# A change to a kernel

A Trainium2 kernel in raw Bass. Each change is traced through the code before it is run; then its result is given, and at the end why.

## The inputs

From the reference program:

~~~python
D_MODEL = 1024
BATCH = 1
SEQ = 256
DEPTH = 2
GRID_W = 64
CTX_LEN = 256
HEAD_DIM = 64
N_Q_HEADS = 8
N_KV_HEADS = 2
Q_PER_KV = N_Q_HEADS // N_KV_HEADS
ATTN_WIDTH = N_Q_HEADS * HEAD_DIM
KV_WIDTH = N_KV_HEADS * HEAD_DIM
N_FOURIER_GROUPS = 8
FOURIER_GROUP_DIM = 64
FOURIER_WIDTH = N_FOURIER_GROUPS * FOURIER_GROUP_DIM
MIX_WIDTH = ATTN_WIDTH + FOURIER_WIDTH
IN_WIDTH = ATTN_WIDTH + 2 * KV_WIDTH + FOURIER_WIDTH
WINDOW = 128
BLOCK = 128
FFN_HIDDEN = -(-8 * D_MODEL // (3 * 256)) * 256
ROPE_THETA = 10000.0
ROPE_PAIRS_PER_AXIS = HEAD_DIM // 4
RMS_EPS = 1e-6
N_MOD = 6
NEG_INF = -1e30
CHUNK = 64
D_RWKV = D_MODEL // 2
RWKV_HEAD = 64
RWKV_HEADS = D_RWKV // RWKV_HEAD
LORA_W = 64
LORA_A = 64
LORA_V = 32
LORA_G = 160
RWKV_GN_EPS = 64e-5
D_MLSTM = D_MODEL // 2
MLSTM_HEADS = 4
MLSTM_HEAD = D_MLSTM // MLSTM_HEADS
CONV_W = 4
MLSTM_NORM_EPS = 1e-5
D_FF = ((8 * D_MODEL // 3 + 255) // 256) * 256
NORM_EPS = 1e-6
HALF = 0.5
N_GATE = 2 * D_MODEL
def setup_inputs(seed=0):
    out = dict(first_inputs(seed))
    for name, value in second_inputs(seed + 1).items():
        if name != "x":
            out[name + "_2"] = value
    return out
def setup_inputs(seed=0):
    import zlib
    import numpy as np
    out = dict(_drawn_inputs(seed))
    spreads = {}
    factors = {'sink': 8.0,
     'rw_w_up_2': 4.106,
     'rw_a0_2': 3.311,
     'rw_k_k_2': 4.796,
     'rw_k_a_2': 2.863,
     'rw_gn_w_2': 3.502,
     'rw_gn_b_2': 7.171,
     'vres_bias_2': 62.32,
     'ml_conv_b_2': 8.0,
     'ml_i_bias_2': 64.0,
     'ml_norm_w_2': 3.248,
     'vres_down_2': 8.0,
     'vres_up_2': 8.0,
     'ffn2_norm_2': 3.263}
    for name, (base, spread) in spreads.items():
        noise = np.random.default_rng([zlib.crc32(name.encode()), seed]).standard_normal(out[name].shape)
        drawn = base * np.exp(spread * noise) if base else spread * noise
        out[name] = __import__('jax').numpy.asarray(drawn.astype(out[name].dtype))
    for name, factor in factors.items():
        out[name] = (out[name] * factor).astype(out[name].dtype)
    return out
~~~

## The kernel

This version passes the check below. Parts that the changes do not touch are left out, as marked.

~~~python
from contextlib import ExitStack
import numpy as np
import concourse.bass as bass
from concourse import mybir
F32 = mybir.dt.float32
F32R = mybir.dt.float32r
ALU = mybir.AluOpType
ACT = mybir.ActivationFunctionType
AX_X = mybir.AxisListType.X
P = 128
D = 1024
T = 256
KD = D // P
LAYERS = 2
# ... lines 15 to 17 left out
HD = 64
# ... lines 19 to 26 left out
MIXED = MISC + 1
T_VECTOR = MIXED + 2
XG2, IROW, FROW, VROW = 0, 32, 64, 96
A_ADA = 0
# ... lines 31 to 37 stand in the diff
PROJ1, OUT1 = 5, 4
B1_LAYER = PROJ1 + OUT1 + FT
A_B1.append(A_B1[0] + B1_LAYER)
PROJ2, BR2, OUT2 = 24, 4, 4
# ... lines 42 to 45 left out
PIECES = 4
# ... lines 47 to 54 left out
LEVELS = [2, 4, 8, 16, 32]
# ... lines 56 to 70 left out
def constants():
# ... lines 72 to 85 left out
    norm = 1.0 / np.sqrt(T * HD)
# ... lines 87 to 92 left out
    c1 = dict(cos=np.cos(ang).T[pair], sin=np.sin(ang).T[pair], rot=rot, dft=dft, chc=chc, chs=-chs,
# ... lines 94 to 114 left out
        for which in range(2):
            fold[strip * STRIP + which, which] = 1.0
    c2 = dict(ident=np.eye(P), twice=2.0 * np.eye(P), fold=fold, ones=np.ones((P, P)), headones=two, headsum=headsum.reshape(P, -1),
# ... lines 118 to 122 left out
              one=np.ones((P, 1)), **{f"lev{m}": block(m) for m in LEVELS}, **{"self": self_})
# ... lines 124 to 131 left out
def program(nc, wa, wd, c1_in, c2_in, vec_in, small_in, four_in, x_in, ctx_in, out):
    with ExitStack() as ctx:
        def sb(name, *shape, dtype=F32):
            return ctx.enter_context(nc.sbuf_tensor(name, [P, *shape], dtype))
        def sem(name):
            return ctx.enter_context(nc.semaphore(name))
# ... lines 138 to 140 left out
        nsq = sb("nsq", KD, T)
        nrt = sb("nrt", T)
        nst = sb("nst", 4)
        warm = sb("warm", 32)
# ... lines 145 to 157 left out
        with nc.sbuf_tensor("work", [P, WORK], F32) as work:
# ... lines 159 to 164 left out
        def const(name):
            return c2[:, C2[name][0]:C2[name][1]]
# ... lines 167 to 181 left out
        h2 = place(KD, 2 * T)
# ... lines 183 to 193 left out
        early = work[:, 0:ADA_EARLY * 2 * KD * P].rearrange("p (g a b c) -> p g a b c", a=2, b=KD, c=P)
        fu = place(QT, 2 * T)
        hn = work[:, top[0] - KD * T:top[0]].rearrange("p (a b) -> p a b", b=T)
        xc = place(KD, T)
# ... lines 198 to 202 left out
        c1 = place(C1_N)
        wfour = place(LAYERS * QT, P)
# ... lines 205 to 233 left out
        ya, yb = gg, bhc
        inv_norm = tmp[0:8, 3, :]
        umix = work[:, 6 * QT * T:8 * QT * T].rearrange("p (a b) -> p a b", b=T)
        a_loaded = [sem("a_loaded0"), sem("a_loaded1")]
# ... lines 238 to 245 stand in the diff
        norm_sq, norm_sum, norm_part, norm_tok, norm_rt, norm_rstd, norm_all, norm_scaled, norm_out = (
            sem(n) for n in ("norm_sq", "norm_sum", "norm_part", "norm_tok", "norm_rt", "norm_rstd", "norm_all",
                             "norm_scaled", "norm_out"))
        proj_ready, proj_free = sem("proj_ready"), sem("proj_free")
        hi_a, hi_d, v_ready, hh_ready, hl_ready = (
            sem(n) for n in ("hi_a", "hi_d", "v_ready", "hh_ready", "hl_ready"))
        dn_bank = sem("dn_bank")
        gu_done, dn_done, sg_ready, hid_mul, hid_rounded, hid_ready, ffn_out = (
            sem(n) for n in ("gu_done", "dn_done", "sg_ready", "hid_mul", "hid_rounded", "hid_ready", "ffn_out"))
        resid = sem("resid")
        rope_rot, rope_sin, rope_cos, rope_out = (sem(n) for n in ("rope_rot", "rope_sin", "rope_cos", "rope_out"))
        fo_dft, fo_fu, fo_ch, fo_fm, fo_w, fo_out = (
            sem(n) for n in ("fo_dft", "fo_fu", "fo_ch", "fo_fm", "fo_w", "fo_out"))
        at_sc, at_win, at_mx, at_nm, at_exp, at_snk, at_den, at_rd, at_pn, at_tr, at_pt, at_pv, at_o = (
            sem(f"at_{n}") for n in ("sc", "win", "mx", "nm", "exp", "snk", "den", "rd", "pn", "tr", "pt", "pv", "o"))
        z_zero, kab, z_diff = sem("z_zero"), sem("kab"), sem("z_diff")
        rw_v, rw_a, rw_p, vres_v, vres_a, vres_p, lev_v, lev_a, lev_p, lev_g, ch_v, ch_a, ch_p = (
            sem(n) for n in ("rw_v", "rw_a", "rw_p", "vres_v", "vres_a", "vres_p", "lev_v", "lev_a", "lev_p", "lev_g",
                             "ch_v", "ch_a", "ch_p"))
        ml_v, ml_a, ml_p = (sem(n) for n in ("ml_v", "ml_a", "ml_p"))
        mh_arg, mh_s, mh_em, mh_nd, mh_am, mh_pm, mh_ee, mh_ems, mh_dn, mh_abs, mh_rc, mh_h = (
            sem(f"mh_{n}") for n in ("arg", "s", "em", "nd", "am", "pm", "ee", "ems", "dn", "abs", "rc", "h"))
        t_hi_ready, t_half, t_even, t_done, t_free = (
            sem(n) for n in ("t_hi_ready", "t_half", "t_even", "t_done", "t_free"))
        br_ready, br_part, br_free = (sem(n) for n in ("br_ready", "br_part", "br_free"))
# ... lines 271 to 285 left out
        n_id = {}
        order = []
        for l in range(LAYERS):
            order += [("pre_mix", l, 0), ("pre_mix", l, 1)]
# ... lines 290 to 296 left out
        n_two, onto_id = {}, {}
        for i, key in enumerate(order):
            n_id[key] = i
            if key[0] == "pre_mix":
                n_two[key] = len(n_two)
            if key[0] in ("post_mix", "post_ffn"):
                onto_id[key] = len(onto_id)
# ... lines 304 to 310 stand in the diff
            ada_from[name] = n
            n += count
        assert n == LAYERS * NMOD // 2 and ada_from["M00"] >= NMOD // 2 and ada_from["B1"] >= NMOD // 2 + ADA_FIRST
        def ada_stage(name):
            return (f"ada{name}", A_ADA + ada_from[name], dict(ada_parts)[name], None)
        stages = [ada_stage("0")]
        for l in range(LAYERS):
            stages += [ada_stage(f"B{l}"), (f"proj1{l}", A_B1[l], PROJ1, None), ada_stage(f"L{l}")]
# ... lines 319 to 330 left out
            n += count
        tile0, first0, n, m = {}, {}, 0, 0
        for name, count in [(f"{s}1{l}", t) for l in range(LAYERS) for s, t in (("proj", 10), ("out", KD))]:
            tile0[name], first0[name] = n, m
# ... lines 335 to 341 stand in the diff
        def ada_chunk(g):
            name = [m for m, _ in ada_parts if ada_from[m] <= g][-1]
            return chunk0[f"ada{name}"] + g - ada_from[name]
        def early_chunk(g):
# ... lines 346 to 352 stand in the diff
            elif value > 0:
                eng.wait_ge(semaphore, value)
        def norm_bank(key):
            return 6 + n_id[key] % 2
        def rstd_of(key):
            return ps[:, norm_bank(key), T:2 * T]
# ... lines 359 to 368 left out
        def shift_of(l, part, which):
            return lambda k: mod[:, l * NMOD + part * KD + k, which:which + 1]
        def gain_of(l, i, which):
            return lambda k: gain[:, l, i, k, which:which + 1]
        def token_cols(l, which):
            return slice(which * T, which * T + T)
        block = ctx.enter_context(nc.Block())
        @block.sync
        def _(sp):
            def load_a(c, slot, src, wait=True):
                if wait:
                    sp.wait_ge(a_used, c - 1)
                sp.dma_start(ring_a[:, slot].rearrange("p a b c -> p (a b c)"), src).then_inc(a_loaded[slot], 16)
            def load_d(d, slot, src, wait=True):
                if wait:
                    sp.wait_ge(d_used, d - 1)
                sp.dma_start(ring_d[:, slot].rearrange("p a b -> p (a b)"), src).then_inc(d_loaded[slot], 16)
            for name, first, count, call in stages:
                c0 = chunk0[name]
                if call is None:
                    i = 0
                    if c0 == 0:
                        load_a(0, 0, wa[first], wait=False)
                        load_a(1, 1, wa[first + 1], wait=False)
                        for g in range(ADA_EARLY):
                            sp.dma_start(early[:, g].rearrange("p a b c -> p (a b c)"),
                                         wa[A_ADA + ada_from["early"] + g]).then_inc(early_loaded[g], 16)
# ... lines 396 to 420 left out
            sp.wait_ge(norm_out, n_id[("final", 0, 0)] + 1)
            sp.dma_start(out, nsq[:, :, :]).then_inc(out_stored, 16)
            sp.wait_ge(out_stored, 16)
        @block.gpsimd
        def _(pool):
            def rest_h(key):
                sid = split_id[key]
                for k in range(KD):
                    pool.wait_ge(hh_ready, sid * KD + k + 1)
                    nc.gpsimd.tensor_tensor(h_lo[:, k, :], nsq[:, k, :], h_hi[:, k, :].bitcast(F32), ALU.subtract)\
                        .then_inc(hl_ready if k < KD - 1 else norm_out, 1)
            for l, which in ((0, 0), (0, 1), (1, 0)):
                rest_h(("pre_ffn", l, which))
            pool.wait_ge(norm_out, n_id[("post_ffn", 1, 0)] + 1)
            pool.wait_ge(fo_out, 3 * QT)
            nc.gpsimd.memset(z[:, :, 0:1], 0.0).then_inc(z_zero, 1)
            for l in range(LAYERS):
                if l:
                    pool.wait_ge(rw_p, RP.at("lg", l - 1))
                pool.dma_start(small, small_in[l]).then_inc(small_loaded, 16)
                def rest_t(t, i=None):
                    n, c = l * NT2 + t, chunk0[f"proj2{l}"] + t // 2
                    wait(pool, t_hi_ready, n + 1, i, 4)
                    for part in range(2):
                        k = slice(part * KD // 2, (part + 1) * KD // 2)
# ... lines 446 to 451 left out
                with pool.Fori(0, (NT2 - T_VECTOR) // 4) as i:
                    for u in range(4):
                        rest_t(T_VECTOR + u, i)
                for t in range(NT2 - (NT2 - T_VECTOR) % 4, NT2):
                    rest_t(t)
                rest_h(("ffn2", l, 0))
        @block.scalar
# ... lines 459 to 466 stand in the diff
                                 ACT.Silu).then_inc(cs_ready, 1)
            def norm(key, src, call=None, ready=None, onto=None, first=None, also=None, summed=None):
                n = n_id[key]
                nc.scalar.activation(warm[:, n:n + 1], const("one"), ACT.Sqrt)
                if call is not None:
                    round_a(call, 0)
                if first is not None:
                    first()
                for i in range(PIECES):
                    k = slice(i * KD // PIECES, (i + 1) * KD // PIECES)
                    if ready is not None:
                        act.wait_ge(resid, PIECES * ready + i + 1)
                    if onto is not None and i < PIECES - 1:
                        act.wait_ge(onto_part, (PIECES - 1) * onto_id[onto] + i + 1)
                    elif onto is not None:
                        act.wait_ge(norm_out, n_id[onto] + 1)
                    if summed is None:
                        nc.scalar.activation(nsq[:, k, :], src[:, k, :], ACT.Square).then_inc(norm_sq, 1)
                        continue
                    if i < PIECES - 1:
                        act.wait_ge(dn_bank, (summed - 3) * (PIECES - 1) + i + 1)
                    else:
                        act.wait_ge(dn_done, (summed + 1) * FT)
                    nc.scalar.activation(nsq[:, k, :], ps[:, i, :].rearrange("p (a t) -> p a t", t=T), ACT.Square,
# ... lines 491 to 498 stand in the diff
                nc.scalar.activation(nst[:, 0:2], ps[:, norm_bank(key), T:T + 2], ACT.Sqrt, bias=const("eps_rms"),
                                     scale=1.0 / D).then_inc(norm_rt, 1)
            def round_a(call, f, i=None):
                c, t = chunk0[f"ffn{call}"] + f, call * FT + f
                n = 16 * (c // 2 + 1)
                act.wait_ge(a_loaded[c % 2], n if i is None else i * 16 + n)
# ... lines 505 to 507 left out
            def round_d(call, f, i=None):
                d = call * FT + f
                n = 16 * (d // 2 + 1)
                act.wait_ge(d_loaded[d % 2], n if i is None else i * 16 + n)
                wait(act, dn_done, d - 1, i)
                nc.scalar.copy(d_hi[:, f % 2], ring_d[:, d % 2]).then_inc(hi_d, 1)
            def round_h(sid, modulated=None):
                for k in range(KD):
                    act.wait_ge(v_ready, sid * KD + k + 1)
                    if modulated is None:
                        nc.scalar.copy(h_hi[:, k, :], nsq[:, k, :]).then_inc(hh_ready, 1)
                    else:
                        gains, shift = modulated
# ... lines 521 to 542 left out
            def tile_ready(stage, i):
                if i % 2:
                    act.wait_ge(a_used, chunk0[stage] + i // 2 + 1)
                else:
                    act.wait_ge(proj_ready, first0[stage] + i // 2 + 1)
            def empty(stage, i, dst, cols=slice(0, T)):
                tile_ready(stage, i)
                src = ps[:, 4 + (tile0[stage] + i) % 2, cols]
                if len(dst.shape) == 3:
                    src = src.rearrange("p (a b) -> p a b", b=P)
                nc.scalar.copy(dst, src).then_inc(proj_free, 1)
            def fourier(call, l, which):
# ... lines 555 to 560 left out
                for j in range(QT):
                    act.wait_ge(fo_w, call * QT + j + 1)
                    nc.scalar.copy(mixin[:, QT + j, token_cols(l, which)], ps[:, j, T:2 * T]).then_inc(fo_out, 1)
            def attention(call, l, which):
                n_keys = 2 * T if which == 0 else T
                def exps(w, kv):
# ... lines 567 to 570 left out
                    nc.scalar.activation(probs[:, kv, 0:n_keys], ps[:, kv, 0:n_keys], ACT.Exp, scale=HD ** -0.5,
                                         bias=tiny[:, kv, 1:2], accum_out=tiny[:, kv, 2:3]).then_inc(at_exp, 1)
                def sinks(w, kv):
                    h = kv * 4 + w % 4
                    nc.scalar.activation(tiny[:, kv, 3:4], vcol("sink", l * 8 + h), ACT.Exp,
                                         bias=tiny[:, kv, 1:2]).then_inc(at_snk, 1)
# ... lines 577 to 588 left out
                for w in range(PAIRS + 2):
                    if w < PAIRS:
# ... lines 591 to 594 left out
                    if 1 <= w <= PAIRS:
# ... lines 596 to 599 left out
                    for g in ada_steps(l, which, w):
                        ada(g)
            def ada(g):
                u = g % 2
                if early_chunk(g) is not None:
                    act.wait_ge(ada_early, early_chunk(g) + 1)
# ... lines 606 to 634 stand in the diff
                nc.scalar.copy(raw[:, 0, 0:T], ps[:, bank, 0:T])
                nc.scalar.copy(kall[:, T:2 * T], ps[:, bank, T:2 * T]).then_inc(proj_free, 1)
                for j in range(QT):
                    empty(stage, 1 + j, raw[:, 1 + j, 0:n_q], slice(0, n_q))
                empty(stage, 1 + QT, v_tok, slice(0, 2 * T))
                for j in range(QT):
                    empty(stage, 2 + QT + j, u_tok[:, 0:n_blk, j * P:(j + 1) * P], slice(0, n_blk * P))
# ... lines 642 to 646 left out
                for j in range(KD):
                    empty(f"out1{l}", j, mix[:, j, 0:n_q], slice(0, n_q))
                for which in ([0, 1] if l == 0 else [0]):
                    act.wait_ge(proj_free, tile0[f"out1{l}"] + KD)
                    norm(("post_mix", l, which), mix[:, :, token_cols(l, which)])
# ... lines 652 to 654 left out
                    norm(("pre_ffn", l, which), x[:, :, :] if which == 0 else xc, call, onto=("post_mix", l, which),
                         also=lambda: ada(g1))
# ... lines 657 to 661 left out
            for l in range(LAYERS):
# ... lines 663 to 680 left out
                def empty_t(t, i=None):
                    wait(act, t_done, l * NT2 + t + 1, i, 4)
                    to = z[:, t, 1:T + 1] if i is None else z[:, bass.ds(i * 4 + t, 1), 1:T + 1]
                    src = ps[:, 4 + t % 2, 0:T]
# ... lines 685 to 714 left out
                for j in range(QT):
                    ins = nc.scalar.activation(lw[:, j, :], ps[:, j // 2, j % 2 * T:j % 2 * T + T], ACT.Sigmoid,
                                               bias=vcol(f"w0{l}", j))
                ins.then_inc(rw_a, 1)
                act.wait_ge(rw_p, RP.at("la", l))
                for j in range(QT):
                    ins = nc.scalar.activation(aa[:, j, :], ps[:, 2 + j // 2, j % 2 * T:j % 2 * T + T], ACT.Sigmoid,
                                               bias=vcol(f"a0{l}", j))
# ... lines 723 to 728 left out
                if l:
                    act.wait_ge(vres_p, 1)
                    for j in range(QT):
                        ins = nc.scalar.activation(vg[:, j, :], ps[:, j // 2, j % 2 * T:j % 2 * T + T], ACT.Sigmoid,
                                                   bias=vcol("vbias1", j))
# ... lines 734 to 737 left out
                nc.scalar.activation(tmp[0:8, 3, :], ps[0:8, 2, 0:T], ACT.Sqrt).then_inc(rw_a, 1)
# ... lines 739 to 741 left out
                nc.scalar.activation(e2, lcum, ACT.Exp, scale=-1.0).then_inc(rw_a, 1)
                def to_tokens(dst, banks):
                    src = ps[:, banks:banks + 2, :].rearrange("p b (u c) -> p (b u) c", c=P)
# ... lines 745 to 759 left out
                nc.scalar.activation(row_m, ps[0:4, 6, T:2 * T], ACT.Abs, bias=vcol(f"fb{l}", 0)[0:4]).then_inc(ml_a, 1)
                act.wait_ge(ml_a, MA.at("ab", l))
                nc.scalar.activation(row_m, row_m, ACT.Exp, scale=-1.0).then_inc(ml_a, 1)
                act.wait_ge(ml_a, MA.at("ex", l))
                nc.scalar.activation(row_m, row_m, ACT.Ln, bias=const("one")[0:4]).then_inc(ml_a, 1)
                empty_values(MV + 2)
                act.wait_ge(ml_v, MVS.at("c3", l))
                nc.scalar.activation(nsq[:, :, :], nsq[:, :, :], ACT.Silu).then_inc(ml_a, 1)
# ... lines 768 to 780 left out
                nc.scalar.activation(hN, hc, ACT.Square).then_inc(ml_a, 1)
                empty_gate(gates_at("mean", 1)[0])
                act.wait_ge(ml_p, MP.at("var", l))
                nc.scalar.activation(yb, ps[:, 2:4, :].rearrange("p a (b t) -> p (a b) t", t=T), ACT.Sqrt,
                                     bias=const("eps_ml"), scale=1.0 / P).then_inc(ml_a, 1)
# ... lines 786 to 804 left out
                nc.scalar.activation(small_y[:, 4, :], small_y[:, 3, :], ACT.Sqrt, bias=const("eps_gn"),
                                     scale=1.0 / HD).then_inc(rw_a, 1)
                act.wait_ge(rw_p, RP.at("yT", l))
                src = ps[0:64, 0:4, :].rearrange("p b (u c) -> p (b u) c", c=P)
# ... lines 809 to 818 left out
        def _(dve):
            nc.vector.memset(cs[:, :, :], 0.0).then_inc(cs_zero, 1)
            dve.wait_ge(vec_loaded, 16)
# ... lines 822 to 828 left out
            def ada(g, i=None):
                u, at = g % 2, g * 2
                dve.wait_ge(ada_turned, g + 1 if i is None else i * 2 + (g + 1))
                to = slice(at, at + 2) if i is None else bass.ds(i * 4 + at, 2)
                bias = slice(b0 + at, b0 + at + 2) if i is None else bass.ds(i * 4 + (b0 + at), 2)
                nc.vector.tensor_tensor(
                    mod[:, to, :], ps[:, 4 + u, T:T + 4].rearrange("p (a b) -> p a b", b=2),
                    vec[:, bias][:, :, None].to_broadcast([P, 2, 2]), ALU.add).then_inc(ada_free, 1)
            def gains(done, chunks, which):
                dve.wait_ge(ada_free, chunks)
                parts = [(1, "pre_mix", 1.0), (2, "post_mix", 0.0), (4, "pre_ffn", 1.0), (5, "post_ffn", 0.0)]
                for l, i in which:
                    part, name, plus = parts[i]
                    v0, v1 = V[f"{name}{l}"]
                    ins = nc.vector.scalar_tensor_tensor(
                        gain[:, l, i], mod[:, l * NMOD + part * KD:l * NMOD + (part + 1) * KD, :], plus,
# ... lines 845 to 858 stand in the diff
                                                          ALU.mult, ALU.mult)
                if onto is not None:
                    m, step = onto_id[key], KD // PIECES
                    for i in range(PIECES + 1):
                        if i < PIECES:
                            for k in range(i * step, (i + 1) * step):
                                ins = scale(k)
                            ins.then_inc(onto_scaled, 1)
                        if i:
                            ks = slice((i - 1) * step, i * step)
                            dve.wait_ge(onto_scaled, PIECES * m + i)
                            nc.vector.tensor_tensor(onto[:, ks, :], onto[:, ks, :], dst[:, ks, :], ALU.add)\
                                .then_inc(onto_part if i < PIECES else norm_out, 1)
                    return
                for k in range(KD):
                    ins = scale(k)
                    if shifted:
                        ins.then_inc(norm_scaled, 1)
                if not shifted:
                    ins.then_inc(norm_out, 1)
            def rest_a(call, f, i=None):
                c, t = chunk0[f"ffn{call}"] + f, call * FT + f
                for part in range(2):
                    n = 2 * t + part + 1
                    dve.wait_ge(hi_a, n if i is None else i * 4 + n)
# ... lines 884 to 888 left out
                wait(dve, hi_d, d + 1, i)
                nc.vector.tensor_tensor(d_lo[:, f % 2], ring_d[:, d % 2], d_hi[:, f % 2].bitcast(F32), ALU.subtract)\
                    .then_inc(d_used, 1)
            def norm_split(key, src, call=None, gains=None):
# ... lines 893 to 900 stand in the diff
                        ins = nc.vector.tensor_tensor(hn[:, k, :], src[:, k, :], rstd_of(key), ALU.mult)
                    else:
                        ins = nc.vector.scalar_tensor_tensor(nsq[:, k, :], src[:, k, :], gains(k), rstd_of(key),
                                                             ALU.mult, ALU.mult)
# ... lines 905 to 930 left out
            def attention(call, l, which):
# ... lines 932 to 948 left out
                def normalise(w, kv):
# ... lines 950 to 955 left out
                    nc.vector.reciprocal(tiny[:, r, 5:6], tiny[:, r, 4:5]).then_inc(at_rd, 1)
# ... lines 957 to 961 left out
                for w in range(PAIRS + 1):
                    if w < PAIRS:
# ... lines 964 to 967 left out
                    chunks = [g - 1 for g in ada_steps(l, which, w) if g > ada_from[f"L{l}"]]
                    for g in chunks[:1]:
                        ada(g)
                    if w < PAIRS:
                        normalise(w, 0)
                        normalise(w, 1)
                    for g in chunks[1:]:
# ... lines 975 to 995 stand in the diff
                rot = ps[:, 0:3, :].rearrange("p a (b t) -> p (a b) t", t=T)[:, 0:5, :]
                nc.vector.tensor_tensor(rtmp, rot, sin, ALU.mult).then_inc(rope_sin, 1)
                nc.vector.tensor_tensor(raw[:, :, 0:T], raw[:, :, 0:T], cos, ALU.mult).then_inc(rope_cos, 1)
                dve.wait_ge(rope_sin, l + 1)
# ... lines 1000 to 1005 left out
                ada(ada_from[f"M{l}0"] - 1)
                gains(2 * l + 2, ada_from[f"M{l}0"], [(0, 1), (0, 2), (0, 3)] if l == 0 else [(1, 1), (1, 2)])
                for which in ([0, 1] if l == 0 else [0]):
                    res = x[:, :, :] if which == 0 else xc
                    mixed = mix[:, :, token_cols(l, which)]
                    norm(("post_mix", l, which), mixed, gain_of(l, 1, which), hn, onto=res)
                    dve.wait_ge(norm_out, n_id[("post_mix", l, which)] + 1)
                    g0, g1 = fill(f"M{l}{which}")
# ... lines 1014 to 1025 left out
                    for i in range(PIECES):
                        k = slice(i * KD // PIECES, (i + 1) * KD // PIECES)
                        dve.wait_ge(norm_sq, PIECES * n_id[post] + i + 1)
# ... lines 1029 to 1036 left out
            def half_to_x(key):
                for b in range(PIECES):
                    dve.wait_ge(norm_sq, PIECES * n_id[key] + b + 1)
# ... lines 1040 to 1043 left out
            dve.wait_ge(norm_out, n_id[("post_ffn", 1, 0)] + 1)
            for l in range(LAYERS):
# ... lines 1046 to 1058 left out
                dve.wait_ge(resid, PIECES * (3 * l + 1))
# ... lines 1060 to 1112 left out
                nc.vector.reciprocal(inv_norm, tmp[0:8, 3, :]).then_inc(rw_v, 1)
# ... lines 1114 to 1192 left out
                for h in range(5):
# ... lines 1194 to 1206 left out
                    if h >= 1:
# ... lines 1208 to 1216 left out
                        nc.vector.reciprocal(dn[:, o, :], dn[:, o, :]).then_inc(mh_rc, 1)
# ... lines 1218 to 1223 left out
                def standardise(j):
                    nc.vector.reciprocal(yb[:, j, :], yb[:, j, :]).then_inc(ml_v, 1)
# ... lines 1226 to 1285 left out
                nc.vector.reciprocal(stat(5), stat(4)).then_inc(rw_v, 1)
# ... lines 1287 to 1315 left out
                dve.wait_ge(resid, PIECES * (3 * l + 2))
# ... lines 1317 to 1319 left out
                dve.wait_ge(resid, PIECES * (3 * l + 3))
            norm(("final", 0, 0), x, lambda k: vcol("final", k), nsq)
        @block.tensor
        def _(pe):
            ones, ident = const("ones"), const("ident")
            def chunk_here(c, slot, i=None):
                n = 16 * (c // 2 + 1)
                pe.wait_ge(a_loaded[slot], n if i is None else i * 16 + n)
            pe.wait_ge(cs_ready, 1)
            def ada(g, halfway=None):
                u, n = g % 2, early_chunk(g)
                if n is not None:
                    pe.wait_ge(early_loaded[n], 16)
                    tiles, done = early[:, n], ada_early
                else:
                    c = ada_chunk(g)
                    chunk_here(c, c % 2)
                    tiles, done = ring_a[:, c % 2], a_used
                if g >= 2:
                    pe.wait_ge(ada_free, g - 1)
                for k in range(KD):
                    strip = slice(k % STRIPS * STRIP, (k % STRIPS + 1) * STRIP)
                    mm = nc.tensor.matmul(ps[strip, 4 + u, 0:T].rearrange("p (a b) -> p a b", b=P), cs[:, k, :],
                                          tiles[:, :, k, :], start=(k < STRIPS), stop=(k >= KD - STRIPS),
                                          tile_position=(0, strip.start))
                mm.then_inc(done, 1)
                if halfway is not None:
                    ada_turn(halfway)
# ... lines 1348 to 1354 left out
            def norm_sums(key):
                n, bank = n_id[key], norm_bank(key)
                if n:
                    pe.wait_ge(norm_rstd, n)
                for k in range(KD):
                    strip = slice(k % STRIPS * STRIP, (k % STRIPS + 1) * STRIP)
                    pe.wait_ge(norm_sq, PIECES * n + k * PIECES // KD + 1)
                    mm = nc.tensor.matmul(ps[strip, bank, 0:T], ones[:, 0:STRIP], nsq[:, k, :], start=(k < STRIPS),
                                          stop=(k >= KD - STRIPS), tile_position=(0, strip.start))
                mm.then_inc(norm_sum, 1)
            def norm_tokens(key):
                n, bank = n_id[key], norm_bank(key)
                pe.wait_ge(norm_part, n + 1)
                for b in range(2):
                    mm = nc.tensor.matmul(ps[:, bank, T + b:T + b + 1], nrt[:, b * P:(b + 1) * P],
                                          const("fold")[:, 0:1], start=True, stop=True)
                mm.then_inc(norm_tok, 1)
            def norm_spread(key):
                n, bank = n_id[key], norm_bank(key)
                pe.wait_ge(norm_rstd, n + 1)
                for b in range(2):
                    mm = nc.tensor.matmul(ps[:, bank, T + b * P:T + (b + 1) * P],
                                          nst[:, 2 + b:3 + b].to_broadcast([P, P]), ident, start=True, stop=True)
                mm.then_inc(norm_all, 1)
            def norm(key):
                norm_sums(key)
                norm_tokens(key)
                norm_spread(key)
# ... lines 1383 to 1387 left out
            def split_here(key, k):
                if k < KD - 1:
                    pe.wait_ge(hl_ready, split_id[key] * (KD - 1) + k + 1)
                else:
                    pe.wait_ge(norm_out, n_id[key] + 1)
            def ffn(call, key):
# ... lines 1394 to 1420 left out
                if call >= 3:
                    pe.wait_ge(norm_out, n_id[("post_ffn", 1, 0)] + 1)
                    pe.wait_ge(resid, PIECES * (3 * ((call - 3) // 2) + (call - 3) % 2 * 2))
                    for n in range(KD):
                        nc.tensor.matmul(ps[:, n // 2, n % 2 * T:n % 2 * T + T], const("twice"), x[:, n, :],
# ... lines 1426 to 1429 left out
                with pe.Fori(0, (FT - 2) // 2) as i:
                    for u in range(2):
                        gate_up(2 + u, i)
                        down(1 + u, i)
# ... lines 1434 to 1446 stand in the diff
            def project_tokens(stage, i, h, blocks):
                p, slot = tile0[stage] + i, (chunk0[stage] + i // 2) % 2
                if i % 2 == 0:
                    chunk_here(chunk0[stage] + i // 2, slot)
# ... lines 1451 to 1456 left out
                tile_done(mm, stage, i)
# ... lines 1458 to 1480 left out
            def attention(call, l, which):
# ... lines 1482 to 1504 left out
                def values(w):
# ... lines 1506 to 1509 left out
                    for b in range(nb):
                        for kv in range(2):
                            half = slice(kv * HD, kv * HD + HD)
# ... lines 1513 to 1517 left out
                for w in range(PAIRS + 1):
                    if w:
                        turn(w - 1)
                    for g in ada_steps(l, which, w):
                        ada(g)
                        if g > ada_from[f"L{l}"]:
                            ada_turn(g - 1)
                    if w + 1 < PAIRS:
                        scores(w + 1)
                    if w:
                        values(w - 1)
            ada(0)
# ... lines 1530 to 1542 stand in the diff
                    norm(("pre_mix", l, 0))
                    norm(("pre_mix", l, 1))
                    pe.wait_ge(hid_mul, 2 * FT)
                for g in fill(f"B{l}"):
# ... lines 1547 to 1558 stand in the diff
                        project_tokens(stage, i, h2, 4 if i == QT + 1 else n_q // P)
                    if i == 6:
                        pe.wait_ge(proj_free, tile0[stage] + 5)
                        pe.wait_ge(const_loaded, 32)
# ... lines 1563 to 1570 left out
                ada_turn(ada_from[f"M{l}0"] - 1)
                pe.wait_ge(ada_free, ada_from[f"M{l}0"])
                pe.wait_ge(at_o, fcall * 8)
                for i in range(KD):
                    project(f"out1{l}", i, mixin, slice(0, n_q))
# ... lines 1576 to 1593 left out
            for l in range(LAYERS):
# ... lines 1595 to 1616 left out
                def value_tiles(t):
# ... lines 1618 to 1621 left out
                    for b in range(2):
                        for k in range(KD):
                            cols = slice(b * P, (b + 1) * P)
# ... lines 1625 to 1638 left out
                pe.wait_ge(small_loaded, 16 * (l + 1))
                half = lambda j: slice(j % 2 * T, j % 2 * T + T)
                cols = lambda j: slice(j * P, j * P + P)
# ... lines 1642 to 1876 left out
def lay_out(a):
# ... lines 1878 to 1918 left out
        for name, src in (("pre_mix", "norm_pre_mix"), ("post_mix", "norm_post_mix"), ("pre_ffn", "norm_pre_ffn"),
                          ("post_ffn", "norm_post_ffn"), ("ffn1", "ffn1_norm_2"), ("mix", "mix_norm_2"),
                          ("ffn2", "ffn2_norm_2"), ("conv_b", "ml_conv_b_2"), ("w0", "rw_w0_2"), ("a0", "rw_a0_2"),
                          ("k_k", "rw_k_k_2"), ("k_a", "rw_k_a_2"), ("r_k", "rw_r_k_2"), ("gn_w", "rw_gn_w_2"),
                          ("gn_b", "rw_gn_b_2"), ("ml_w", "ml_norm_w_2")):
# ... lines 1924 to 1927 left out
        for name, src in (("ib", "ml_i_bias_2"), ("fb", "ml_f_bias_2")):
# ... lines 1929 to 1935 left out
    c1, c2 = constants()
# ... lines 1937 to 1950 left out
~~~

## The check

Each version is built for the chip and then run in the instruction-level simulator with its race detector on. The run must end, and the outputs must be finite and agree with the reference within bounds. A version can fail by a data race, a semaphore race, a deadlock, NaN or inf, wrong values, a read of memory that it has not written, or a refusal by the build. The simulator fills memory that was never written with NaN and refuses most reads of bytes that still belong to an earlier tile.

## Change 1, to the kernel above

~~~diff
--- before.py
+++ after.py
@@ -31,7 +31,7 @@
 ADA_FIRST = KD
 ADA_EARLY = ADA_FIRST - 2
 ADA_FILL = 2
-ADA_STEP0, ADA_STEP1 = 9, 12
+ADA_STEP0, ADA_STEP1 = 10, 12
 PAIRS = 8
 STRIPS, STRIP = 4, 32
 A_B1 = [LAYERS * NMOD // 2]
@@ -238,8 +238,9 @@
         d_loaded = [sem("d_loaded0"), sem("d_loaded1")]
         a_used, d_used = sem("a_used"), sem("d_used")
         early_loaded = [sem(f"early_loaded{i}") for i in range(ADA_EARLY)]
-        in_loaded, vec_loaded, c2_loaded, const_loaded, small_loaded, out_stored = (
-            sem(n) for n in ("in_loaded", "vec_loaded", "c2_loaded", "const_loaded", "small_loaded", "out_stored"))
+        x_loaded, xc_loaded, h2_part = sem("x_loaded"), sem("xc_loaded"), sem("h2_part")
+        vec_loaded, c2_loaded, const_loaded, small_loaded, out_stored = (
+            sem(n) for n in ("vec_loaded", "c2_loaded", "const_loaded", "small_loaded", "out_stored"))
         cs_zero, cs_ready, ada_early, ada_row, ada_turned, ada_free, gain_ready = (
             sem(n) for n in ("cs_zero", "cs_ready", "ada_early", "ada_row", "ada_turned", "ada_free", "gain_ready"))
         onto_scaled, onto_part = sem("onto_scaled"), sem("onto_part")
@@ -304,7 +305,7 @@
         ffns = [(0, 0), (0, 1), (1, 0)] + [(2, 0), (3, 0), (4, 0), (5, 0)]
         a_dram_ffn = [A_B1[0] + PROJ1 + OUT1, A_B1[1] + PROJ1 + OUT1,
                       A_B2[0], A_B2[0] + FT + PROJ2 + BR2 + OUT2, A_B2[1], A_B2[1] + FT + PROJ2 + BR2 + OUT2]
-        ada_parts = [("0", ADA_FIRST - ADA_EARLY), ("early", ADA_EARLY), ("B0", ADA_FILL), ("L0", 2 * ADA_STEP0), ("M00", ADA_FILL), ("M01", ADA_FILL),
+        ada_parts = [("0", ADA_FIRST - ADA_EARLY), ("early", ADA_EARLY), ("B0", 0), ("L0", 2 * ADA_STEP0), ("M00", ADA_FILL), ("M01", ADA_FILL),
                      ("B1", ADA_FILL), ("L1", ADA_STEP1), ("M10", ADA_FILL)]
         ada_from, n = {}, 0
         for name, count in ada_parts:
@@ -335,7 +336,7 @@
             n += count
             m += count // 2
         def ada_steps(l, which, w):
-            each = [1 if l == 0 or n % 4 else 2 for n in range(PAIRS + 1)]
+            each = [2 if n % 4 == 0 and (l or n == 4) else 1 for n in range(PAIRS + 1)]
             assert sum(each) == (ADA_STEP0, ADA_STEP1)[l]
             first = ada_from[f"L{l}"] + which * ADA_STEP0 + sum(each[:w])
             return range(first, first + each[w]) if w <= PAIRS else []
@@ -346,7 +347,7 @@
             n = g - ada_from["early"]
             return n if 0 <= n < ADA_EARLY else None
         def fill(name):
-            return range(ada_from[name], ada_from[name] + ADA_FILL)
+            return range(ada_from[name], ada_from[name] + dict(ada_parts)[name])
         def wait(eng, semaphore, value, i=None, step=2):
             if i is not None:
                 eng.wait_ge(semaphore, i * step + value)
@@ -459,8 +460,8 @@
         def _(act):
             act.dma_start(vec[:, :], vec_in).then_inc(vec_loaded, 16)
             act.dma_start(c2[:, :], c2_in).then_inc(c2_loaded, 16)
-            act.dma_start(x[:, :, :], x_in).then_inc(in_loaded, 16)
-            act.dma_start(xc, ctx_in).then_inc(in_loaded, 16)
+            act.dma_start(x[:, :, :], x_in).then_inc(x_loaded, 16)
+            act.dma_start(xc, ctx_in).then_inc(xc_loaded, 16)
             act.wait_ge(vec_loaded, 16)
             act.wait_ge(cs_zero, 1)
             nc.scalar.activation(cs[:, :, 0:2], vec[:, V["c"][0]:V["c"][1]].rearrange("p (k w) -> p k w", w=2),
@@ -491,8 +492,17 @@
                                          scale=0.5).then_inc(norm_sq, 1)
                 if also is not None:
                     also()
-                act.wait_ge(norm_sum, n + 1)
+                norm_rows(key)
+                norm_root(key)
+            def norm_squares(src):
+                for i in range(PIECES):
+                    k = slice(i * KD // PIECES, (i + 1) * KD // PIECES)
+                    nc.scalar.activation(nsq[:, k, :], src[:, k, :], ACT.Square).then_inc(norm_sq, 1)
+            def norm_rows(key):
+                act.wait_ge(norm_sum, n_id[key] + 1)
                 nc.scalar.copy(nrt[:, :], ps[:, norm_bank(key), 0:T]).then_inc(norm_part, 1)
+            def norm_root(key):
+                n = n_id[key]
                 act.wait_ge(norm_tok, n + 1)
                 if n:
                     act.wait_ge(norm_rstd, n)
@@ -606,29 +616,53 @@
                 else:
                     act.wait_ge(a_used, ada_chunk(g) + 1)
                 nc.scalar.copy(ada_rows[:, u, :], ps[:, 4 + u, 0:T]).then_inc(ada_row, 1)
-            for g in range(ADA_FIRST):
-                ada(g)
-                if g == ADA_FIRST - 4:
-                    act.wait_ge(in_loaded, 32)
-                    act.wait_ge(c2_loaded, 16)
-                    norm(("pre_mix", 0, 0), x[:, :, :])
-                if g == ADA_FIRST - 3:
-                    norm(("pre_mix", 0, 1), xc)
-            act.dma_start(c1, c1_in).then_inc(const_loaded, 16)
-            act.dma_start(wfour.rearrange("p a b -> p (a b)"), four_in).then_inc(const_loaded, 16)
+            first, second = ("pre_mix", 0, 0), ("pre_mix", 0, 1)
+            ada(0)
+            ada(1)
+            ada(2)
+            act.wait_ge(c2_loaded, 16)
+            act.wait_ge(x_loaded, 16)
+            nc.scalar.activation(warm[:, 0:1], const("one"), ACT.Sqrt)
+            norm_squares(x[:, :, :])
+            ada(3)
+            norm_rows(first)
+            act.wait_ge(xc_loaded, 16)
+            norm_squares(xc)
+            ada(4)
+            norm_root(first)
+            ada(5)
+            norm_rows(second)
+            ada(6)
+            norm_root(second)
+            ada(7)
             fcall = acall = 0
             for l in range(LAYERS):
                 if l:
                     norm(("pre_mix", l, 0), x[:, :, :], onto=("post_ffn", 0, 0))
                     norm(("pre_mix", l, 1), xc, onto=("post_ffn", 0, 1))
-                for which in range(2):
-                    for k in range(KD):
-                        act.wait_ge(norm_scaled, n_two[("pre_mix", l, which)] * KD + k + 1)
-                        to = h2[:, k, token_cols(l, which)]
-                        ins = nc.scalar.activation(to, to, ACT.Identity, bias=shift_of(l, 0, which)(k))
-                    ins.then_inc(norm_out, 1)
                 for g in fill(f"B{l}"):
                     ada(g)
+                def shifted(which, k):
+                    act.wait_ge(norm_scaled, n_two[("pre_mix", l, which)] * KD + k + 1)
+                    to = h2[:, k, token_cols(l, which)]
+                    gains = gain_of(l, 0, which)(k) if (l, which) == (0, 0) else 1.0
+                    return nc.scalar.activation(to, to, ACT.Identity, scale=gains, bias=shift_of(l, 0, which)(k))
+                def finish(which, k, ins):
+                    if k == KD - 1:
+                        ins.then_inc(norm_out, 1)
+                    elif which:
+                        ins.then_inc(h2_part, 1)
+                if l == 0:
+                    act.wait_ge(gain_ready, 1)
+                    for k in range(KD):
+                        for which in range(2):
+                            finish(which, k, shifted(which, k))
+                    act.dma_start(c1, c1_in).then_inc(const_loaded, 16)
+                    act.dma_start(wfour.rearrange("p a b -> p (a b)"), four_in).then_inc(const_loaded, 16)
+                else:
+                    for which in range(2):
+                        for k in range(KD):
+                            finish(which, k, shifted(which, k))
                 stage, n_q, n_blk = f"proj1{l}", (2 * T, T)[l], (4, 2)[l]
                 tile_ready(stage, 0)
                 bank = 4 + tile0[stage] % 2
@@ -845,14 +879,14 @@
                         vec[:, v0:v1][:, :, None].to_broadcast([P, KD, 2]), ALU.add, ALU.mult)
                 ins.then_inc(gain_ready, 1)
                 dve.wait_ge(gain_ready, done)
-            def norm(key, src, gains, dst, shifted=False, onto=None, also=None):
+            def inverse(key):
+                dve.wait_ge(norm_rt, n_id[key] + 1)
+                nc.vector.reciprocal(nst[:, 2:4], nst[:, 0:2]).then_inc(norm_rstd, 1)
+            def norm(key, src, gains, dst, shifted=False, onto=None):
                 n = n_id[key]
                 if n_two.get(key):
                     dve.wait_ge(norm_scaled, n_two[key] * KD)
-                dve.wait_ge(norm_rt, n + 1)
-                nc.vector.reciprocal(nst[:, 2:4], nst[:, 0:2]).then_inc(norm_rstd, 1)
-                if also is not None:
-                    also()
+                inverse(key)
                 dve.wait_ge(norm_all, n + 1)
                 def scale(k):
                     return nc.vector.scalar_tensor_tensor(dst[:, k, :], src[:, k, :], gains(k), rstd_of(key),
@@ -893,8 +927,7 @@
                 n, sid = n_id[key], split_id[key]
                 if call is not None:
                     rest_a(call, 0)
-                dve.wait_ge(norm_rt, n + 1)
-                nc.vector.reciprocal(nst[:, 2:4], nst[:, 0:2]).then_inc(norm_rstd, 1)
+                inverse(key)
                 dve.wait_ge(norm_all, n + 1)
                 for k in range(KD):
                     if gains is None:
@@ -975,21 +1008,31 @@
                         ada(g)
             acall = 0
             for l in range(LAYERS):
-                def modulation():
-                    for g in range(ADA_FIRST - 3, ADA_FIRST):
+                if l == 0:
+                    first, second = ("pre_mix", 0, 0), ("pre_mix", 0, 1)
+                    for g in range(4):
                         ada(g)
+                    inverse(first)
+                    ada(4)
+                    dve.wait_ge(norm_all, n_id[first] + 1)
+                    for k in range(KD):
+                        if k == KD // 2:
+                            ada(5)
+                        nc.vector.tensor_tensor(h2[:, k, 0:T], x[:, k, :], rstd_of(first), ALU.mult)\
+                            .then_inc(norm_scaled, 1)
+                    ada(6)
+                    inverse(second)
+                    ada(7)
                     gains(1, ADA_FIRST, [(0, 0)])
-                if l == 0:
-                    with dve.Fori(0, ADA_FIRST // 2 - 2) as i:
-                        ada(0, i)
-                        ada(1, i)
-                    ada(ADA_FIRST - 4)
-                    dve.wait_ge(in_loaded, 32)
-                norm(("pre_mix", l, 0), x, gain_of(l, 0, 0), h2[:, :, 0:T], shifted=True,
-                     also=modulation if l == 0 else None)
-                norm(("pre_mix", l, 1), xc, gain_of(l, 0, 1), h2[:, :, T:2 * T], shifted=True)
-                for g in fill(f"B{l}"):
-                    ada(g)
+                    dve.wait_ge(norm_all, n_id[second] + 1)
+                    for k in range(KD):
+                        nc.vector.scalar_tensor_tensor(h2[:, k, T:2 * T], xc[:, k, :], gain_of(0, 0, 1)(k),
+                                                       rstd_of(second), ALU.mult, ALU.mult).then_inc(norm_scaled, 1)
+                else:
+                    norm(("pre_mix", l, 0), x, gain_of(l, 0, 0), h2[:, :, 0:T], shifted=True)
+                    for g in fill(f"B{l}"):
+                        ada(g)
+                    norm(("pre_mix", l, 1), xc, gain_of(l, 0, 1), h2[:, :, T:2 * T], shifted=True)
                 dve.wait_ge(const_loaded, 32)
                 cos, sin = (const1(n)[:, None, :].to_broadcast([P, 5, T]) for n in ("cos", "sin"))
                 dve.wait_ge(rope_rot, l + 1)
@@ -1434,13 +1477,17 @@
                 down(FT - 1)
             def tile_done(mm, stage, i):
                 mm.then_inc(a_used if i % 2 else proj_ready, 1)
-            def project(stage, i, h, cols):
+            def project(stage, i, h, cols, mixed=None):
                 p, slot = tile0[stage] + i, (chunk0[stage] + i // 2) % 2
                 if i % 2 == 0:
                     chunk_here(chunk0[stage] + i // 2, slot)
                 if p >= 2:
                     pe.wait_ge(proj_free, p - 1)
                 for k in range(KD):
+                    if mixed is not None and k < KD - 1:
+                        pe.wait_ge(h2_part, mixed * (KD - 1) + k + 1)
+                    elif mixed is not None:
+                        pe.wait_ge(norm_out, n_id[("pre_mix", mixed, 1)] + 1)
                     mm = nc.tensor.matmul(ps[:, 4 + p % 2, 0:cols.stop - cols.start], ring_a[:, slot, i % 2, k, :],
                                           h[:, k, cols], start=(k == 0), stop=(k == KD - 1))
                 tile_done(mm, stage, i)
@@ -1530,13 +1577,17 @@
             pe.wait_ge(c2_loaded, 16)
             for g in range(1, ADA_FIRST):
                 ada(g, g - 1)
-                if g == ADA_FIRST - 3:
-                    norm(("pre_mix", 0, 0))
-                if g == ADA_FIRST - 2:
+                if g == 3:
+                    norm_sums(("pre_mix", 0, 0))
+                if g == 4:
+                    norm_tokens(("pre_mix", 0, 0))
+                if g == 5:
+                    norm_spread(("pre_mix", 0, 0))
                     norm_sums(("pre_mix", 0, 1))
+                if g == 6:
                     norm_tokens(("pre_mix", 0, 1))
+            norm_spread(("pre_mix", 0, 1))
             ada_turn(ADA_FIRST - 1)
-            norm_spread(("pre_mix", 0, 1))
             fcall = 0
             for l in range(LAYERS):
                 if l:
@@ -1547,12 +1598,12 @@
                     ada(g)
                 for g in fill(f"B{l}"):
                     ada_turn(g)
-                pe.wait_ge(norm_out, n_id[("pre_mix", l, 1)] + 1)
+                pe.wait_ge(norm_out, n_id[("pre_mix", l, 1)])
                 pe.wait_ge(ada_free, ada_from[f"L{l}"])
                 stage, n_q = f"proj1{l}", (2 * T, T)[l]
                 for i in range(10):
                     if i == 0:
-                        project(stage, i, h2, slice(0, 2 * T))
+                        project(stage, i, h2, slice(0, 2 * T), mixed=l)
                     elif i <= QT:
                         project(stage, i, h2, slice(0, n_q))
                     else:
~~~

### Trace

1. Inventory, in diff order.
 - `ADA_STEP0` becomes 10, the B0 part becomes 0 long, and `ada_steps` and `fill` change: chunk numbering, PSUM banks 4/5.
 - `in_loaded` is split into `x_loaded` and `xc_loaded`; `h2_part` is new.
 - ACT: `norm` is split into `norm_squares`, `norm_rows`, `norm_root`; the start-up is unrolled; the h2 shift is rewritten, in layer 0 with a gain as `scale`; the c1/wfour loads move later; the B1 copies come before the shifts.
 - DVE: `inverse` is factored out; the layer-0 start is unrolled, with an unscaled h2 first half; in layer 1 the B1 chunks move between the two norms.
 - PE: `project` takes `mixed`; start-up norm pieces (banks 6/7) are re-spread; the `norm_out` wait drops by one.

2. Do the chunk counts still add up? The parts are 2 + 6 + 0 + 20 + 2 + 2 + 2 + 12 + 2 = 48, with 48 required (NMOD = 6·8 = 48, times 2 layers, halved). `ada_from` gives B0 = 8, L0 = 8, M00 = 28, M01 = 30, B1 = 32, L1 = 34, M10 = 46. The assert needs M00 >= 24 and B1 >= 24 + 8 = 32; both hold. `each` for l = 0 has a 2 only at n = 4, sum 10; for l = 1 it has 2 at 0, 4, 8, sum 12. `ada_chunk(8)` takes the last name with `ada_from[m] <= 8`, which is L0, so the empty B0 does not mislead it. How SP loads a stage of count 0 is in left-out lines.

3. Start-up on PE, with its waits:
 - `ada(0)`; `ada(1)`, turn 0; `ada(2)` (ada_free 1), turn 1; `ada(3)` (2), turn 2, sums of the first norm (norm_sq 1..4).
 - `ada(4)` (3), turn 3, tokens first (norm_part 1); `ada(5)` (4), turn 4, spread first (norm_rstd 1), sums second (norm_sq 5..8).
 - `ada(6)` (5), turn 5, tokens second (norm_part 2); `ada(7)` (6), turn 6; spread second (norm_rstd 2); turn 7.

 DVE runs ada 0..3, `inverse(first)`, ada 4, four h2 tiles, ada 5, four more, ada 6, `inverse(second)`, ada 7, gains. Each DVE ada(g) up to g = 6 needs turn g, which follows PE ada(g+1), which needs its chunk loaded and ada_free g. `inverse(first)` needs norm_tok 1, which PE reaches after turn 3. `inverse(second)` needs norm_tok 2, reached after turn 5 and `norm_part` 2; ACT gives that after its ada 5. Turn 7 needs ACT's ada 7, which follows `norm_root(second)`. Every wait has an earlier producer; start-up proceeds.

4. Could ACT overwrite nsq, nrt or nst too soon? `norm_squares(xc)` follows `norm_rows(first)`, which waits norm_sum 1, so PE has read the first nsq. The second nrt copy follows `norm_root(first)`, which waits norm_tok 1. The second nst write waits norm_rstd 1. DVE writes `nst[:, 2:4]` again only after norm_all 1, so the first spread has read it. The banks are 6 and 7, each handed over by these same counts.

5. DVE lost its `in_loaded` wait. Does it read x before the load? It reads x after norm_all 1, which descends from `norm_sq`, issued after `act.wait_ge(x_loaded, 16)`. The chain for xc is the same through norm_all 2. The loads are ordered ahead of those reads.

6. Does the early h2 write hit `early` tiles still unread? `early` is work floats 0..12287, 2048 per chunk. The first h2 write comes after DVE ada 4, so PE has finished ada 5; chunks 0..3 (floats 0..8191) are spent by then. Where `h2` lands depends on left-out placement lines, so this stays undecided by the printed text.

7. Are the layer-0 values right? The first half is x·rstd, then ACT computes `scale*in + bias` with the gain as a [P,1] operand, as the Trainium skill's ScalarE page describes ACTIVATE. ACT waits `gain_ready` 1, which follows ada_free 8, covering the shift columns too. The second half is gained by DVE and has scale 1.0. The norm_scaled targets are k+1 and 8+k+1.

8. `h2_part` in layer 0: ACT issues (0,k) then (1,k), and the increment sits on (1,k); ScalarE is strict FIFO on the PSUM page. PE waits k+1 for k = 0..6 and norm_out 2 for k = 7. The preceding wait of norm_out 1 is met by (0,7). In layer 1 the target is 7 + k + 1 and the count reaches 14. These counts match.

9. Layer 1 next, with n the id of ("pre_mix", 1, 1). DVE:
 - `norm(("pre_mix", l, 0), ...)`: inverse, norm_rstd reaches n; norm_all n; scales.
 - `for g in fill(f"B{l}"): ada(g)`: g = 32, 33, with `dve.wait_ge(ada_turned, g + 1 ...)`, hence 33 and then 34.
 - `norm(("pre_mix", l, 1), ...)`: its `inverse` would raise norm_rstd to n + 1.

 PE for l = 1: `norm(("pre_mix", l, 0))`, `norm(("pre_mix", l, 1))`, `pe.wait_ge(hid_mul, 2 * FT)`, ada 32 and 33, then `ada_turn(g)` for 32 and 33. PE's `norm` is sums, tokens and spread back to back, and `norm_spread` begins with `pe.wait_ge(norm_rstd, n + 1)`.

10. Can PE get past the spread of ("pre_mix", 1, 1)? It needs n + 1 reciprocals. The one that supplies the last is DVE's `inverse(("pre_mix", 1, 1))`, behind DVE's ada 32. Ada 32 needs ada_turned 33. Earlier turns are 0..31, giving 32, and turn 32 stands on PE after that very spread. In the old DVE order both norms came before the B1 chunks, so the reciprocal did not depend on the turn.

11. Could another route break the cycle? Turn 31 is the last of part M01, so the 33rd turn can only be 32; PE issues its stream in order and is stopped at the sequencer's wait. norm_rstd is raised only by `inverse`, on DVE, which is stopped too. ACT can finish both squares, copies and roots, since norm_tok for n precedes the spread, but it then waits in `ada(32)` for a_used from the blocked PE. SP supplies no semaphore that either side wants. The start-up avoided this because PE's spread was interleaved with the turns; layer 1's PE order was left alone.

12. Forecast: the numbering, start-up and h2 hand-offs hold on the printed lines, with the overlap of h2 and `early` undecidable. The layer-1 cycle is certain on every schedule: PE holds at norm_rstd n + 1 while DVE holds at ada_turned 33. The run should stop there in deadlock.

Verdict before the run: it deadlocks (chance of passing: 3 in 100).

### Result

The version deadlocked.

~~~text
DeadlockException: Deadlock detected!
simulate(): machine quiescent with 35 timeline(s) still parked — deadlock:
  core 0 I-15499: parked on SemWait { wait: SyncWait { sync_type: semaphore, id: 104, ant_name: Some("a_used"), wait_mode: sem_ge_reg, wait_value: None, wait_reg: Some("SP_tmp_313") }, receive_overhead_ns: 0 }
  core 0 I-1913: parked on SemWait { wait: SyncWait { sync_type: semaphore, id: 104, ant_name: Some("a_used"), wait_mode: sem_ge_imm, wait_value: Some(80), wait_reg: None }, receive_overhead_ns: 8 }
  core 0 I-4404: parked on SemWait { wait: SyncWait { sync_type: semaphore, id: 124, ant_name: Some("ada_turned"), wait_mode: sem_ge_imm, wait_value: Some(33), wait_reg: None }, receive_overhead_ns: 7 }
[cut]
~~~

## Trying a fix

Steps 9 to 11 found it: `ada_turned` at 33 is DVE's `ada(32)`, and `a_used` at 80 is likely ACT's `ada(32)`. The cut list shows no `norm_rstd` line. PE must take only the last spread past the turns; restoring DVE's old order would undo the overlap.

~~~diff
--- before.py
+++ after.py
@@ -1593,5 +1593,6 @@
                 if l:
                     norm(("pre_mix", l, 0))
-                    norm(("pre_mix", l, 1))
+                    norm_sums(("pre_mix", l, 1))
+                    norm_tokens(("pre_mix", l, 1))
                     pe.wait_ge(hid_mul, 2 * FT)
                 for g in fill(f"B{l}"):
@@ -1599,4 +1600,6 @@
                 for g in fill(f"B{l}"):
                     ada_turn(g)
+                if l:
+                    norm_spread(("pre_mix", l, 1))
                 pe.wait_ge(norm_out, n_id[("pre_mix", l, 1)])
                 pe.wait_ge(ada_free, ada_from[f"L{l}"])
~~~

ACT's second root needs only the tokens, so ACT reaches chunks 32 and 33, PE turns them, DVE adds them and then raises `norm_rstd` for the spread. Every wait gains an earlier producer and no count moves. The norm uses banks 6 and 7, the chunks 4 and 5, so the new order should share no bank. The remaining risk is a fault in layer 1 or the later phases that the stop hid; it weighs little. Chance of passing: 89 in 100.

The patched version passed the check.

The run confirms that with `norm_spread` after the two turns layer 1 proceeds and the whole kernel ends with agreeing outputs; the patched version was not run on a chip. The patch cures the fault and keeps DVE's B1 chunks between the norms. It gives up the early second spread: PE issues it only after chunks 32 and 33. DVE's order is the other place to mend. Giving 80 to ACT leaned on left-out stage lines, as "likely" said.

## Why change 1 failed

The rule, from the code, is that a wait must not precede, on its own engine, the increment that its producer waits for. Before the change DVE issued both reciprocals ahead of the B1 chunks, so PE's two norms could finish before DVE waited for the turn of a B1 chunk. A chip would hang as well: the waits can never be met, which the Trainium skill's page on debugging hangs lists as a kernel-level cause.

The trace in hindsight. The forecast was right; steps 9 to 11 decided it. PE's own wait on `norm_rstd` is not among the printed lines of the message, but the patch moved only PE's last spread past the turns, and the run then ended, which bears out the cycle. The patched version keeps the numbering, start-up and `h2_part` hand-offs, and its pass settles those in the simulator, and the doubt over h2 against `early` in step 6 there too. Steps 2 and 6 leaned on left-out lines for SP's zero-count stage and for placement, and said so.

To carry over. When work is moved between two calls on one engine, list the semaphores that the later call raises, with the counts that it brings them to, and check that the moved work's producer does not first wait, directly or through another engine, for a count that only the later call reaches.
